# A change to a kernel

A Trainium2 kernel in Tile. Each change is traced through the code before it is run; then its result is given, and at the end why.

## The reference

~~~python
import jax, jax.numpy as jnp
from jax import lax
import numpy as np
D_MODEL = 1024
BATCH = 1
SEQ = 512
DEPTH = 2
CHUNK = 64
N_MIXERS = 2
N_A_LAYERS = (DEPTH + 1) // 2
N_B_LAYERS = DEPTH // 2
SGU_CHUNK = 2 * CHUNK
SGU_HALF = D_MODEL
SGU_GROUPS = 16
SGU_GROUP_DIM = SGU_HALF // SGU_GROUPS
RWKV_HEAD_DIM = 64
RWKV_HEADS = D_MODEL // RWKV_HEAD_DIM
DECAY_LORA = 64
AAA_LORA = 64
GATE_LORA = 160
GN_EPS = 64e-5
N_SHIFT_MIX = 6
FFN_DIM = 2816
CONV_WIDTH = 3
RMS_EPS = 1e-6
kernel_name = "hybrid_sgu_rwkv7_convffn_trunk"
def rms_norm(x, g):
    xf = x.astype(jnp.float32)
    y = xf * lax.rsqrt(jnp.mean(xf * xf, axis=-1, keepdims=True) + RMS_EPS)
    return (y * g.astype(jnp.float32)).astype(x.dtype)
def sgu_mixer(h, w_in, b_in, g_v, w_s, b_s, w_out):
    B, S, _ = h.shape
    z = jax.nn.gelu(h @ w_in + b_in, approximate=False)
    u, v = jnp.split(z, 2, axis=-1)
    v = rms_norm(v, g_v)
    n_blk = S // SGU_CHUNK
    v = v.reshape(B, n_blk, SGU_CHUNK, SGU_GROUPS, SGU_GROUP_DIM)
    causal = jnp.tril(jnp.ones((SGU_CHUNK, SGU_CHUNK), dtype=bool))
    w_causal = jnp.where(causal[None], w_s, 0)
    v = jnp.einsum('gts,bnsgc->bntgc', w_causal, v) + b_s.T[None, None, :, :, None]
    y = u * v.reshape(B, S, SGU_HALF)
    return y @ w_out
def token_shift(x):
    return jnp.pad(x, ((0, 0), (1, 0), (0, 0)))[:, :-1]
def wkv7_scan(r, w, k, v, a, b):
    B, S, H, N = r.shape
    def step(state, inp):
        r_t, w_t, k_t, v_t, a_t, b_t = inp
        sa = jnp.einsum('bhvk,bhk->bhv', state, a_t)
        state = (state * w_t[:, :, None, :]
                 + sa[..., None] * b_t[:, :, None, :]
                 + v_t[..., None] * k_t[:, :, None, :])
        y_t = jnp.einsum('bhvk,bhk->bhv', state, r_t)
        return state, y_t
    xs = tuple(jnp.swapaxes(t, 0, 1) for t in (r, w, k, v, a, b))
    s0 = jnp.zeros((B, H, N, N), jnp.float32)
    _, ys = lax.scan(step, s0, xs)
    return jnp.swapaxes(ys, 0, 1)
def rwkv7_mixer(h, mu, w_r, w_k, w_v, w_o, w0, w1, w2, a0, a1, a2,
                g1, g2, k_k, k_a, r_k, ln_w, ln_b):
    B, S, D = h.shape
    H, N = RWKV_HEADS, RWKV_HEAD_DIM
    f32 = jnp.float32
    xx = token_shift(h) - h
    xr = h + xx * mu[0]
    xw = h + xx * mu[1]
    xk = h + xx * mu[2]
    xv = h + xx * mu[3]
    xa = h + xx * mu[4]
    xg = h + xx * mu[5]
    r = xr @ w_r
    k = xk @ w_k
    v = xv @ w_v
    w = -jax.nn.softplus(-(w0 + jnp.tanh(xw @ w1) @ w2)) - 0.5
    a = jax.nn.sigmoid(a0 + (xa @ a1) @ a2)
    g = jax.nn.sigmoid(xg @ g1) @ g2
    def heads(t):
        return t.reshape(B, S, H, N).astype(f32)
    kk = heads(k * k_k)
    kk = kk * lax.rsqrt(jnp.maximum(jnp.sum(kk * kk, -1, keepdims=True), 1e-24))
    k = k * (1 + (a - 1) * k_a)
    r_h, k_h, v_h, a_h = heads(r), heads(k), heads(v), heads(a)
    decay = jnp.exp(-jnp.exp(heads(w)))
    y = wkv7_scan(r_h, decay, k_h, v_h, -kk, kk * a_h)
    mean = jnp.mean(y, -1, keepdims=True)
    var = jnp.mean(jnp.square(y - mean), -1, keepdims=True)
    y = ((y - mean) * lax.rsqrt(var + GN_EPS)).reshape(B, S, D)
    y = y * ln_w.astype(f32) + ln_b.astype(f32)
    bonus = jnp.sum(r_h * k_h * r_k.astype(f32), -1, keepdims=True) * v_h
    y = (y + bonus.reshape(B, S, D)).astype(h.dtype)
    return (y * g) @ w_o
def conv_ffn(h, w_up, conv_w, conv_b, w_down):
    S = h.shape[1]
    z = h @ w_up
    zp = jnp.pad(z, ((0, 0), (CONV_WIDTH - 1, 0), (0, 0)))
    z = sum(zp[:, j:j + S] * conv_w[j] for j in range(CONV_WIDTH)) + conv_b
    gate, val = jnp.split(z, 2, axis=-1)
    return (jax.nn.silu(gate) * val) @ w_down
def setup_inputs(seed: int = 0) -> dict:
    key = jax.random.key(seed)
    ks = iter(jax.random.split(key, 40))
    f32 = jnp.float32
    def nrm(shape, scale):
        return jax.random.normal(next(ks), shape, f32) * scale
    def gain(shape):
        return 1.0 + 0.05 * jax.random.normal(next(ks), shape, f32)
    D, NA, NB = D_MODEL, N_A_LAYERS, N_B_LAYERS
    H2, F2 = 2 * SGU_HALF, 2 * FFN_DIM
    return {
        "x": nrm((BATCH, SEQ, D), 1.0),
        "norm_mix_g": gain((DEPTH, D)),
        "norm_ffn_g": gain((DEPTH, D)),
        "norm_final_g": gain((D,)),
        "sgu_w_in": nrm((NA, D, H2), D ** -0.5),
        "sgu_b_in": nrm((NA, H2), 0.02),
        "sgu_g_v": gain((NA, SGU_HALF)),
        "sgu_w_s": nrm((NA, SGU_GROUPS, SGU_CHUNK, SGU_CHUNK), 0.5 * SGU_CHUNK ** -0.5),
        "sgu_b_s": gain((NA, SGU_GROUPS, SGU_CHUNK)),
        "sgu_w_out": nrm((NA, SGU_HALF, D), SGU_HALF ** -0.5),
        "rwkv_mu": jax.random.uniform(next(ks), (NB, N_SHIFT_MIX, D), f32),
        "rwkv_w_r": nrm((NB, D, D), D ** -0.5),
        "rwkv_w_k": nrm((NB, D, D), D ** -0.5),
        "rwkv_w_v": nrm((NB, D, D), D ** -0.5),
        "rwkv_w_o": nrm((NB, D, D), D ** -0.5),
        "rwkv_w0": jax.random.uniform(next(ks), (NB, D), f32, minval=-6.0, maxval=-1.0),
        "rwkv_w1": nrm((NB, D, DECAY_LORA), 0.1 * D ** -0.5),
        "rwkv_w2": nrm((NB, DECAY_LORA, D), 0.1 * DECAY_LORA ** -0.5),
        "rwkv_a0": nrm((NB, D), 0.1),
        "rwkv_a1": nrm((NB, D, AAA_LORA), 0.1 * D ** -0.5),
        "rwkv_a2": nrm((NB, AAA_LORA, D), 0.1 * AAA_LORA ** -0.5),
        "rwkv_g1": nrm((NB, D, GATE_LORA), D ** -0.5),
        "rwkv_g2": nrm((NB, GATE_LORA, D), GATE_LORA ** -0.5),
        "rwkv_k_k": 0.85 + 0.05 * jax.random.normal(next(ks), (NB, D), f32),
        "rwkv_k_a": gain((NB, D)),
        "rwkv_r_k": nrm((NB, RWKV_HEADS, RWKV_HEAD_DIM), 0.1),
        "rwkv_ln_w": gain((NB, D)),
        "rwkv_ln_b": nrm((NB, D), 0.02),
        "ffn_w_up": nrm((DEPTH, D, F2), D ** -0.5),
        "ffn_conv_w": nrm((DEPTH, CONV_WIDTH, F2), CONV_WIDTH ** -0.5),
        "ffn_conv_b": nrm((DEPTH, F2), 0.02),
        "ffn_w_down": nrm((DEPTH, FFN_DIM, D), FFN_DIM ** -0.5),
    }
def reference(x, norm_mix_g, norm_ffn_g, norm_final_g,
              sgu_w_in, sgu_b_in, sgu_g_v, sgu_w_s, sgu_b_s, sgu_w_out,
              rwkv_mu, rwkv_w_r, rwkv_w_k, rwkv_w_v, rwkv_w_o,
              rwkv_w0, rwkv_w1, rwkv_w2, rwkv_a0, rwkv_a1, rwkv_a2,
              rwkv_g1, rwkv_g2, rwkv_k_k, rwkv_k_a, rwkv_r_k, rwkv_ln_w, rwkv_ln_b,
              ffn_w_up, ffn_conv_w, ffn_conv_b, ffn_w_down):
    h = x
    for i in range(DEPTH):
        hn = rms_norm(h, norm_mix_g[i])
        j = i // N_MIXERS
        if i % N_MIXERS == 0:
            h = h + sgu_mixer(hn, sgu_w_in[j], sgu_b_in[j], sgu_g_v[j],
                              sgu_w_s[j], sgu_b_s[j], sgu_w_out[j])
        else:
            h = h + rwkv7_mixer(hn, rwkv_mu[j], rwkv_w_r[j], rwkv_w_k[j], rwkv_w_v[j], rwkv_w_o[j],
                                rwkv_w0[j], rwkv_w1[j], rwkv_w2[j],
                                rwkv_a0[j], rwkv_a1[j], rwkv_a2[j],
                                rwkv_g1[j], rwkv_g2[j], rwkv_k_k[j], rwkv_k_a[j], rwkv_r_k[j],
                                rwkv_ln_w[j], rwkv_ln_b[j])
        h = h + conv_ffn(rms_norm(h, norm_ffn_g[i]), ffn_w_up[i], ffn_conv_w[i],
                         ffn_conv_b[i], ffn_w_down[i])
    return rms_norm(h, norm_final_g)
_drawn_inputs = setup_inputs
def setup_inputs(seed=0):
    import zlib
    import numpy as np
    out = dict(_drawn_inputs(seed))
    spreads = {}
    factors = {'sgu_b_in': 3.023,
     'sgu_g_v': 4.26,
     'rwkv_w1': 8.0,
     'rwkv_w2': 8.0,
     'rwkv_a0': 3.486,
     'rwkv_a1': 8.0,
     'rwkv_a2': 8.0,
     'rwkv_ln_w': 2.834,
     'rwkv_ln_b': 8.0,
     'ffn_conv_b': 2.958}
    for name, (base, spread) in spreads.items():
        noise = np.random.default_rng([zlib.crc32(name.encode()), seed]).standard_normal(out[name].shape)
        drawn = base * np.exp(spread * noise) if base else spread * noise
        out[name] = __import__('jax').numpy.asarray(drawn.astype(out[name].dtype))
    for name, factor in factors.items():
        out[name] = (out[name] * factor).astype(out[name].dtype)
    return out
~~~

## The kernel

This version passes the check below. Parts that the changes do not touch are left out, as marked.

~~~python
import math
from contextlib import ExitStack
import numpy as np
import concourse.bacc as bacc
import concourse.bass as bass
import concourse.tile as tile
from concourse import mybir
from concourse.bass_utils import run_bass_kernel_spmd
F32 = mybir.dt.float32
F32R = mybir.dt.float32r
AF = mybir.ActivationFunctionType
ALU = mybir.AluOpType
AX = mybir.AxisListType
PSUM = bass.MemoryType.PSUM
DRAM = bass.MemoryType.DRAM
P = 128
D = 1024
KT = 8
T = 512
NF = 22
C = 64
NCH = T // C
RMS_EPS = 1e-6
# ... lines 24 to 30 stand in the diff
BT, SCAN = 1, 3
BANKS = ("mm", "aux", "e", "us")
PARTS = ("wk", "wv")
PARAMS = [
    ("norm_mix_g", 16), ("norm_ffn_g", 16), ("norm_final_g", 8), ("b_u", 8), ("mu", 48),
    ("w0", 8), ("a0", 8), ("k_k", 8), ("k_a", 8), ("r_k", 8), ("ln_w", 8), ("ln_b", 8),
    ("conv_w", 264), ("conv_b", 88),
# ... lines 38 to 46 left out
def constants():
    c = np.zeros((P, NCST), np.float32)
    i = np.arange(P)
    same = (i[:, None] // C) == (i[None, :] // C)
    c[:, 0:128] = np.eye(P)
    c[:, 128:256] = same
    c[:, 256:384] = np.eye(P) - same / C
    s, t = (i % C)[:, None], np.arange(C)[None, :]
    c[:, 384:448] = s < t
    c[:, 448:512] = s <= t
    c[:, 512:1024] = (np.arange(T) % C != 0)[None, :]
# ... lines 58 to 62 left out
def layout(inp):
    f = {k: np.asarray(v) for k, v in inp.items()}
    def cols(a):
        return a.reshape(-1, P).T
    def tile_m(w):
        k, m = w.shape
        return w.reshape(k // P, P, m // P, P).transpose(2, 1, 0, 3).reshape(m // P, P, (k // P) * P)
    def tile_k(w):
        n = w.shape[1] // 512
        return w.reshape(4, 2, P, n, 512).transpose(3, 0, 2, 1, 4).reshape(n, 4, P, 1024)
    a = {}
    a["xT"] = f["x"][0].T.reshape(KT, P, T)
# ... lines 75 to 78 left out
    a["ws"] = f["sgu_w_s"][0].transpose(2, 0, 1).reshape(P, 16 * P)
    a["bs"] = f["sgu_b_s"][0]
    a["bvg"] = np.stack([f["sgu_b_in"][0, D:], f["sgu_g_v"][0]])
    a["wup"] = np.stack([tile_m(f["ffn_w_up"][l]) for l in range(2)])
    a["wdn"] = np.stack([tile_m(f["ffn_w_down"][l]) for l in range(2)])
    wr = f["rwkv_w_r"][0]
    a["wra"] = tile_k(wr[:, :512])[0]
    a["wrb"] = tile_m(wr[:, 512:])
    a["wv"] = tile_m(f["rwkv_w_v"][0])
    a["wk"] = tile_m(f["rwkv_w_k"][0])
    a["wo"] = tile_m(f["rwkv_w_o"][0])
# ... lines 90 to 97 stand in the diff
        cols(f["norm_mix_g"]), cols(f["norm_ffn_g"]), cols(f["norm_final_g"]), cols(f["sgu_b_in"][0, :D]),
        cols(f["rwkv_mu"]), cols(f["rwkv_w0"]), cols(f["rwkv_a0"]), cols(f["rwkv_k_k"]), cols(f["rwkv_k_a"]),
        cols(f["rwkv_r_k"]), cols(f["rwkv_ln_w"]), cols(f["rwkv_ln_b"]),
        cols(f["ffn_conv_w"]), cols(f["ffn_conv_b"]),
    ]
    a["par"] = np.concatenate(par, axis=1)
    a["cst"] = constants()
    return {k: np.ascontiguousarray(v) for k, v in a.items()}
class Ahead:
    def __init__(self, loads):
        self.loads, self.got = list(loads), []
    def fetch(self):
        if self.loads and not self.got:
            self.got.append(self.loads.pop(0)())
    def take(self, ahead=True):
        self.fetch()
        w = self.got.pop()
        if ahead:
            self.fetch()
        return w
class Emit:
    def __init__(self, ctx, tc, A, out):
        self.tc, self.nc, self.A, self.out = tc, tc.nc, A, out
        nc = tc.nc
        self.gp = gp = ctx.enter_context(tc.tile_pool(name="gp", bufs=1))
        self.wp = ctx.enter_context(tc.tile_pool(name="wp", bufs=2))
        self.xr = ctx.enter_context(tc.tile_pool(name="xring", bufs=1))
        self.cst = gp.tile([P, NCST], F32, name="cst")
        self.par = gp.tile([P, NPAR], F32, name="par")
        self.hz = [gp.tile([P, T + 1], F32, name=f"h{k}") for k in range(KT)]
        self.h = [t[:, 1:] for t in self.hz]
        self.mhalf = gp.tile([P, 1], F32, name="mhalf")
        nc.gpsimd.memset(self.mhalf, -0.5)
        nc.scalar.activation(gp.tile([P, 1], F32, name="first"), self.mhalf, AF.Copy, scale=self.mhalf)
        nc.sync.dma_start(self.par[:, 0:NG], A["par"][:, 0:NG])
        for k in range(KT):
            nc.gpsimd.memset(self.hz[k][:, 0:1], 0.0)
            nc.sync.dma_start(self.h[k], A["xT"][k])
        nc.sync.dma_start(self.cst, A["cst"])
        nc.sync.dma_start(self.par[:, NG:], A["par"][:, NG:])
# ... lines 138 to 143 stand in the diff
        self.x = []
    def c(self, name, w, rows=slice(0, P)):
        return self.cst[rows, COFF[name]:COFF[name] + w]
    def p(self, name, j):
        o = POFF[name] + j
        return self.par[:, o:o + 1]
    def uid(self, s):
        self.n += 1
        return f"{s}_{self.n}"
    def acc(self, tag=None):
        if tag is None:
            self.turn = (self.turn + 1) % 4
            tag = BANKS[self.turn]
        return self.ps.tile([P, T], F32, tag=tag, bufs=2, name=self.uid(tag))
    def dense_steps(self, acc, w, xs, c0=0):
        k = 0
        while k < len(xs):
            n = self.ktiles
            self.dense(acc, w, xs[k:k + n], first=k == 0, last=k + n >= len(xs), c0=c0 + k * P)
            k += n
            yield
    def split(self, pool, src, shape, tag, bufs=None, scale=None, rows=None, lo_eng=None):
        nc = self.nc
        hi = pool.tile(shape, F32R, tag=tag + "h", bufs=bufs, name=self.uid(tag + "h"))
        lo = pool.tile(shape, F32R, tag=tag + "l", bufs=bufs, name=self.uid(tag + "l"))
        r = slice(0, P) if rows is None else slice(0, rows)
        n = src.shape[-1]
        if scale is None:
            nc.scalar.copy(hi[r, :n], src)
            (lo_eng or nc.vector).tensor_tensor(lo[r, :n], src, hi[r, :n].bitcast(F32), ALU.subtract)
        else:
            nc.scalar.activation(hi[r, :n], src, AF.Copy, scale=scale)
            nc.vector.scalar_tensor_tensor(lo[r, :n], src, scale, hi[r, :n].bitcast(F32), ALU.mult, ALU.subtract)
        return hi, lo
    def stack(self, out, x, x_hi_twice=True):
        hi, lo, h2 = (0, 32, 64) if x_hi_twice else (0, 64, 32)
        n = x.shape[-1]
        self.nc.scalar.copy(out[hi:hi + 32, :n], x)
        self.nc.scalar.copy(out[h2:h2 + 32, :n], x)
        self.nc.vector.tensor_tensor(out[lo:lo + 32, :n], x, out[hi:hi + 32, :n].bitcast(F32), ALU.subtract)
    def weights(self, src, n=1024, rows=P, part=512, lo_eng=None, cut=False):
        w = self.wp.tile([P, 1024], F32, tag="w32", bufs=2, name=self.uid("w32"))
        dst = w[:rows, :n]
        if len(src.shape) == 3:
            dst = dst.rearrange("p (m c) -> p m c", m=src.shape[1])
        for c in range(0, n, part) if cut else ():
            self.wq.dma_start(dst[:, c:c + part], src[:, c:c + part])
        if not cut:
            self.wq.dma_start(dst, src)
        return part, [self.split(self.wp, w[:rows, c:min(c + part, n)], [P, 512], "w", bufs=WB, rows=rows, lo_eng=lo_eng if c else None)
# ... lines 194 to 211 stand in the diff
        if whole:
            x = [self.wp.tile([P, 1024], F32, tag="w32", bufs=2, name=self.uid("w32")) for _ in range(2)]
            for i in range(2):
                self.wq.dma_start(x[i], d[:, i])
            return 1024, [tuple(t.bitcast(F32R) for t in x)]
        t = []
        for c in (0, 512):
            x = tuple(self.wp.tile([P, 512], F32R, tag=tag, bufs=WB, name=self.uid(tag)) for tag in ("wh", "wl"))
            for i in range(2):
# ... lines 221 to 226 stand in the diff
        i, o = divmod(c, part)
        return t[i][0][rows, o:o + n], t[i][1][rows, o:o + n]
    def mm3(self, acc, w, x, first, last):
        mm = self.nc.tensor.matmul
        (wh, wl), (xh, xl) = w, x
        mm(acc, wh, xh, start=first, stop=False)
        mm(acc, wh, xl, start=False, stop=False)
        mm(acc, wl, xh, start=False, stop=last)
    def dense(self, acc, w, xs, ncol=P, first=True, last=True, c0=0):
        for k, x in enumerate(xs):
            self.mm3(acc, self.wcols(w, c0 + k * ncol, ncol), x, first and k == 0, last and k == len(xs) - 1)
    def operand(self, src, scale=None, lo_eng=None):
        return self.split(self.xr, src, [P, T], "mx", bufs=10, scale=scale, lo_eng=lo_eng)
    def absorb(self, k, gain):
# ... lines 241 to 243 left out
        if gain is not None:
            self.x.append(self.operand(self.h[k], scale=self.p(*gain[:1], gain[1] + k)))
        if k == 0:
            self.ss = self.gp.tile([P, T], F32, tag="ss", bufs=1, name=self.uid("ss"))
            nc.scalar.activation(self.ss, self.h[k], AF.Square)
        else:
            self.sq = self.gp.tile([P, T], F32, tag="sq", bufs=2, name=self.uid("sq"))
            nc.scalar.activation(self.sq, self.h[k], AF.Square)
            if k < KT - 1:
                nc.gpsimd.tensor_tensor(self.ss, self.ss, self.sq, ALU.add)
    def rstd(self):
# ... lines 255 to 260 left out
        r = self.gp.tile([P, 4], F32, tag="rt", bufs=1, name=self.uid("rt"))
# ... lines 262 to 267 left out
        rb = self.gp.tile([P, T], F32, tag="rb", bufs=1, name=self.uid("rb"))
# ... lines 269 to 276 left out
    def prefetch(self):
        A, ph = self.A, self.next
        self.first = None
# ... lines 280 to 284 left out
    def derive(self):
        V = self.nc.vector
        dpar = self.gp.tile([P, 6, KT], F32, name="dpar")
        omu = self.gp.tile([P, 48], F32, name="omu")
        def pr(name, n=KT):
            return self.par[:, POFF[name]:POFF[name] + n]
        for i, (name, scale, bias) in enumerate((("w0", 0.5, 0.0), ("a0", 0.5, 0.0), ("k_k", -1.0, 0.0),
                                                 ("k_k", 0.5, 0.0), ("k_a", 0.5, 0.0), ("k_a", -0.5, 1.0))):
            V.tensor_scalar(dpar[:, i, :], pr(name), scale, bias, ALU.mult, ALU.add)
        V.tensor_scalar(omu, pr("mu", 48), -1.0, 1.0, ALU.mult, ALU.add)
        self.dpar, self.omu = dpar, omu
        self.mu, self.om = (t.rearrange("p (i k) -> p k i", k=KT) for t in (pr("mu", 48), omu))
    def lowrank_weights(self, src, n, scales):
        w32 = self.wp.tile([P, 1024], F32, tag="w32", bufs=2, name=self.uid("w32"))
        self.wq.dma_start(w32[:, 0:KT * n], src)
        wk = w32[:, 0:KT * n].rearrange("p (k j c) -> p k j c", k=KT, j=len(scales))
        for j, sc in enumerate(scales):
            self.nc.vector.tensor_tensor(wk[:, :, j], wk[:, :, j], sc.unsqueeze(2).to_broadcast([P, KT, n // len(scales)]),
                                         ALU.mult)
        return 512, [self.split(self.wp, w32[:, c:c + 512], [P, 512], "w", bufs=WB) for c in range(0, KT * n, 512)]
    def sgu(self, gain):
        nc, tc, A = self.nc, self.tc, self.A
        with ExitStack() as ctx:
            sp = ctx.enter_context(tc.tile_pool(name="sgu", bufs=1))
            bvg = sp.tile([P, 2, D], F32, name="bvg")
            bs = sp.tile([P, KT, P], F32, name="bs")
            ws = sp.tile([P, 16, P], F32, name="ws")
# ... lines 312 to 327 left out
            for hf in range(2):
                accs = [self.acc() for _ in range(4)]
# ... lines 330 to 359 left out
            rb = next(norm)
# ... lines 361 to 380 left out
                t = sp.tile([P, T], F32, tag="sg", bufs=2, name=self.uid("sg"))
# ... lines 382 to 393 left out
    def ffn(self, l, gain):
        nc, tc, A = self.nc, self.tc, self.A
        with ExitStack() as ctx:
            fp = ctx.enter_context(tc.tile_pool(name=f"ffn{l}", bufs=1))
# ... lines 398 to 403 left out
            parts = self.make_parts(fp) if self.next == "rwkv" else iter(())
            def cw(j, i):
                return self.p("conv_w", (l * 3 + j) * 44 + i)
            for j in range(NF):
                cv, accs = [], []
# ... lines 409 to 417 left out
                if j == 0:
                    rb = next(norm)
# ... lines 420 to 432 left out
            for m in range(KT):
                a = self.acc()
                if m == KT - 1 and self.next == "final":
                    ws = [self.weights(A["wdn"][l, m][:, k * P:min(k + 8, NF) * P], n=(min(k + 8, NF) - k) * P)
                          for k in (0, 8, 16)]
                    accs = [a, self.acc()]
                    outs = [self.output(hs) for hs in halves]
                    for hf, k0, kn in ((0, 0, 8), (1, 0, 8), (0, 8, 8), (0, 16, 6), (1, 8, 4), (1, 12, 4), (1, 16, 6)):
                        hs = halves[hf]
# ... lines 442 to 444 left out
                        self.dense(a, ws[k0 // 8], [(xh[:, hs], xl[:, hs]) for xh, xl in hid[k0:k0 + kn]],
                                   first=k0 == 0, last=k0 == 16, c0=k0 % 8 * P)
# ... lines 447 to 461 left out
    def output(self, hs):
        nc = self.nc
        n = T // 2
        sq = self.gp.tile([P, n], F32, tag="sq", bufs=2, name=self.uid("sq"))
# ... lines 466 to 472 left out
        r = self.gp.tile([P, 4], F32, tag="rt", bufs=1, name=self.uid("rt"))[:, 0:2]
# ... lines 474 to 478 left out
        rb = self.gp.tile([P, T], F32, tag="rb", bufs=1, name=self.uid("rb"))[:, 0:n]
        nc.scalar.copy(rb, z)
        yield
        out = self.out.rearrange("k p t -> p k t")
        for k in range(0, KT, 2):
            o = self.xr.tile([P, 2, n], F32, tag="mxh", bufs=10, name=self.uid("o"))
            for i in range(2):
                h = self.h[k + i][:, hs]
                if k == 4:
                    nc.scalar.activation(o[:, i], h, AF.Copy, scale=self.p("norm_final_g", k + i))
                    nc.gpsimd.tensor_tensor(o[:, i], o[:, i], rb, ALU.mult)
                else:
                    nc.vector.scalar_tensor_tensor(o[:, i], h, self.p("norm_final_g", k + i), rb, ALU.mult, ALU.mult)
            nc.sync.dma_start(out[:, k:k + 2, hs], o)
# ... lines 493 to 496 left out
    def rwkv(self, gain):
        nc, tc, A = self.nc, self.tc, self.A
        V, S, G = nc.vector, nc.scalar, nc.gpsimd
        with ExitStack() as ctx:
            r = self.r = type("Rwkv", (), {})()
            dp = r.dp = ctx.enter_context(tc.tile_pool(name="rdram", bufs=1, space=DRAM))
# ... lines 503 to 509 stand in the diff
            r.rt = [rp.tile([P, 4, T], F32, name=f"rt{g}") for g in range(2)]
            r.dq = lambda i, p: self.dpar[:, i, p:p + 1]
            r.ip = ctx.enter_context(tc.tile_pool(name="invert", bufs=1))
            pctx = ctx.enter_context(ExitStack())
            xp = pctx.enter_context(tc.tile_pool(name="mix", bufs=1))
            r.lr = [xp.tile([P, T], F32R, name=f"lr{i}") for i in range(2)]
            def mix(i, k):
                j = i * KT + k
                t = xp.tile([P, T], F32, tag="mt", bufs=2, name=self.uid("mt"))
                S.activation(t, self.hz[k][:, 0:T], AF.Copy, scale=self.p("mu", j))
                V.scalar_tensor_tensor(t, self.h[k], self.omu[:, j:j + 1], t, ALU.mult, ALU.add)
                return self.operand(t, lo_eng=(G, V)[k % 2])
            r.mix = mix
            with ExitStack() as actx:
                self.rwkv_first(r, actx.enter_context(tc.tile_pool(name="first", bufs=1)))
            self.rwkv_main(r, pctx, gain)
    def rwkv_first(self, r, ep):
        nc, A = self.nc, self.A
# ... lines 528 to 561 stand in the diff
            w = self.weights(A["wra"][kk])
            for j in range(2):
                k = 2 * kk + j
                nc.sync.dma_start(r.hd[k], self.h[k])
                V.scalar_tensor_tensor(self.h[k], self.h[k], self.p("norm_mix_g", KT + k), rb, ALU.mult, ALU.mult)
# ... lines 567 to 585 stand in the diff
            accs = [self.acc() for _ in range(2)]
            for k in range(KT):
                for j in range(2):
                    self.mm3(accs[j], self.wcols(ws[j], k * P, P), xs[k], k == 0, k == KT - 1)
                if m == 2:
                    while len(r.xk) < min(k + 3, KT):
                        r.xk.append(r.mix(2, len(r.xk)))
            for j in range(2):
                S.copy(r.rt[1][:, m + j, :], accs[j])
    def rwkv_main(self, r, ctx, gain):
        nc, tc, A = self.nc, self.tc, self.A
        V, S, G = nc.vector, nc.scalar, nc.gpsimd
        h0, h1 = slice(0, 64), slice(64, 128)
        H = (h0, h1)
        std, btd, vtd, rt, gc, dq = r.std, r.btd, r.vtd, r.rt, r.gc, r.dq
# ... lines 601 to 603 left out
        ep = ctx.enter_context(tc.tile_pool(name="pairs", bufs=1))
        def tile_(shape, tag, bufs):
            return ep.tile(shape, F32, tag=tag, bufs=bufs, name=self.uid(tag))
        def tmp(tag, bufs, w=W2):
            return tile_([P, w], tag, bufs)
# ... lines 609 to 612 left out
        ks, used, done, vdone = {}, set(), set(), set()
        l2 = []
        ti = [ip.tile([P, 4, NCH, C], F32, name=f"ti{g}") for g in range(2)]
        def second_factors(p):
            w32 = self.wp.tile([P, 1024], F32, tag="w32", bufs=2, name=self.uid("w32"))
            l2[:] = [ep.tile([P, 2 * P], F32R, tag=f"l2{i}", bufs=1, name=self.uid("l2")) for i in range(3)]
            for j in range(2):
                w = w32[:, 512 * j:512 * j + 2 * P]
                nc.sync.dma_start(w, A["l2"][j][:, P * p:P * p + 2 * P])
# ... lines 622 to 628 stand in the diff
                ks[m] = tmp("key", NKEY, T)
                S.copy(ks[m], a)
            for m in range(KT - 2):
                a = self.acc("mm")
                yield from self.dense_steps(a, load.take(), r.xk)
                yield from key(m, a)
                yield
            ws = [load.take(), load.take(False)]
            accs = [self.acc("mm") for _ in range(2)]
            xv = []
            for k in range(KT):
                for j in range(2):
                    self.mm3(accs[j], self.wcols(ws[j], k * P, P), r.xk[k], k == 0, k == KT - 1)
                while len(xv) < min(k + 3, KT):
                    xv.append(r.mix(3, len(xv)))
                if k == 4:
                    load.fetch()
                yield
            for j in range(2):
# ... lines 648 to 653 stand in the diff
                    next(late, None)
                for _ in late:
                    yield
                v = ip.tile([P, T], F32, tag="v", bufs=1, name=self.uid("v"))
# ... lines 658 to 663 stand in the diff
            q = self.acc("mm")
            for b in range(4):
                nc.tensor.matmul(q[:, b * P:(b + 1) * P], v[:, b * P:(b + 1) * P], self.c("center", P),
                                 start=True, stop=True)
            q4 = q.rearrange("p (b h f) -> p b h f", b=4, h=2)
            for hd in range(2):
                for par in range(2):
                    S.copy(vt[H[1 - hd], par::2, :], q4[H[par], :, hd, :])
            nc.sync.dma_start(vtd[:, :, m].rearrange("c p f -> p c f"), vt)
            yield
            while m not in done:
                yield
            wb = ip.tile([P, P], F32, tag="wb", bufs=1, name=self.uid("wb"))
            S.activation(wb, self.c("bones", P), AF.Copy, scale=self.p("r_k", m))
            q = self.acc("mm")
            nc.tensor.matmul(q, wb, rt[g][:, i, :], start=True, stop=True)
            b = rt[g][:, i, :]
            V.tensor_tensor(b, q, v, ALU.mult)
            S.activation(b, b, AF.Identity, bias=self.p("ln_b", m))
            vdone.add(m)
            yield
        def scratch(tag):
            return self.gp.tile([P, T], F32, tag=tag, bufs=2 if tag == "sq" else 1, name=self.uid(tag))
        def decay(p, u):
            k, w = ks[p], slice(p % 2 * P, (p % 2 + 1) * P)
            accs = [self.acc("e") for _ in range(2)]
# ... lines 690 to 701 left out
            sq = scratch("sq")
# ... lines 703 to 797 left out
        def invert(g):
# ... lines 799 to 832 left out
            for rows, cols in Q:
                S.copy(tg[rows, :, cols], y[rows])
            for i in range(2):
                for hf in range(2):
                    ps = self.acc("aux").rearrange("p (u t) -> p u t", t=32)
                    us = slice(16 * hf, 16 * hf + 16)
# ... lines 839 to 847 left out
                                                 tile_position=(b1.start, b0.start))
                    for hd in range(2):
                        b0, b1 = Q[2 * hd][0], Q[2 * hd + 1][0]
                        if i == 0:
                            S.copy(off[b1, us], ps[b1])
                        else:
# ... lines 854 to 863 stand in the diff
            self.wq.dma_start(w32[0:32, 512:], A["g2"][P:P + 32, cols])
            ws = ep.tile([P, 512], F32R, tag="gw", bufs=1, name=self.uid("gw"))
            self.stack(ws, w32[0:32, 512:], False)
# ... lines 867 to 872 stand in the diff
            for hd in range(2):
                o = P * (1 - hd)
                nc.sync.dma_start(st[H[hd], o:o + 12 * P], std[g][c, H[hd]].rearrange("p i t -> p (i t)"))
            for hd in range(2):
                nc.sync.dma_start(vu[H[1 - hd], hd], vtd[c, H[1 - hd], ps])
                if c == 0:
# ... lines 879 to 885 stand in the diff
            def ahead():
                for _ in range(2 if g == 1 and c < 2 else 1):
                    self.step(late)
            for c in range(NCH):
                last = c == NCH - 1
                if (g, c) not in chunks:
                    load(g, c)
                st, bt, vu = chunks.pop((g, c))
                if (g, c) != (1, NCH - 1):
                    load(g + last, (c + 1) % NCH)
                if c == 1:
                    with ExitStack() as behind:
                        for eng in (mybir.EngineType.DVE, mybir.EngineType.Activation):
                            behind.enter_context(tc.issue_after(self.last(eng)))
# ... lines 900 to 902 left out
                us = self.acc("us").rearrange("p (a i f) -> p a i f", a=2, i=4)
                e = self.acc("e").rearrange("p (a i f) -> p a i f", a=2, i=4)
# ... lines 905 to 938 left out
                for hd in range(2):
                    S.copy(y[H[c % 2], :, hd, :], e[H[hd], 0])
                ahead()
                yield
                if c % 2 == 1:
                    yield from late
                    late = finish(g, c // 2, y)
            left.append(late)
        def finish(g, b, y):
            y3 = y.rearrange("p i h f -> p (i h) f")
            ts = slice(b * P, (b + 1) * P)
            sq = tile_([P, 2 * 4, C], "ysq", 2)
            S.activation(sq, y3, AF.Square)
            yield
            ss, rs = tmp("gs", 2, 8), tmp("gr", 2, 8)
            V.tensor_reduce(ss, sq, AX.X, ALU.add)
            self.rsqrt(ep, rs, ss, 1.0 / C, GN_EPS)
            yield
            V.tensor_tensor(y3, y3, bc(rs, C), ALU.mult)
            yield
            q = self.acc("aux")
            for i in range(4):
                nc.tensor.transpose(q[:, i * P:(i + 1) * P], y[:, i].rearrange("p h f -> p (h f)"), self.c("ident", P))
            for i in range(4):
                o = rt[g][:, i, ts]
                V.scalar_tensor_tensor(o, q[:, i * P:(i + 1) * P], self.p("ln_w", 4 * g + i), o, ALU.mult, ALU.add)
# ... lines 965 to 973 stand in the diff
                    for j in range(2):
                        c = slice((i + j) * P, (i + j + 1) * P)
                        self.mm3(q[:, j], (wh[:, c], wl[:, c]), [x[:, hs] for x in sg[0:2]], True, False)
# ... lines 977 to 986 stand in the diff
        def project():
            def load(g, m):
                return self.weights(A["wo"][m:m + 2, :, 512 * g:512 * g + 512].rearrange("m p c -> p m c"), lo_eng=G)
            ws = Ahead([lambda g=g, m=m: load(g, m) for g in range(2) for m in range(0, KT, 2)] + [self.prefetch])
            def back(m):
                if m < KT:
                    nc.sync.dma_start(self.h[m], r.hd[m])
            for g in range(2):
                while g not in gated:
                    yield
                for m in range(KT):
# ... lines 998 to 1001 left out
                    if m % 2 == 0:
                        w = ws.take()
                    a = self.acc("mm")
                    yield from self.dense_steps(a, w, outs[g], c0=m % 2 * 512)
                    V.tensor_tensor(self.h[m], self.h[m], a, ALU.add)
                    if g == 1:
                        self.absorb(m, gain)
        def take(gen, n):
            for _ in range(n):
                if next(gen, self) is self:
                    return
                yield
        def until(gen, end):
            for _ in gen:
# ... lines 1016 to 1018 left out
        fill = projections()
        main = pairs()
        self.weave(until(main, lambda: 3 in done), None, fill, *RATES[0], ktiles=STEPS[0])
        inv = invert(0)
        for _ in take(inv, FIRST0):
            pass
        self.weave(until(main, lambda: KT - 2 in done), inv, fill, *RATES[1], ktiles=STEPS[1])
# ... lines 1026 to 1037 stand in the diff
            next(fill, None)
        self.weave(scan(0), inv, fill, *RATES[2], ktiles=STEPS[2])
        for _ in inv:
            pass
        for _ in fill:
            pass
        fill = project()
        self.weave(scan(1, left.pop()), None, fill, *RATES[3], ktiles=STEPS[3])
        self.weave(left.pop(), None, fill, *RATES[4], ktiles=STEPS[4])
        for _ in fill:
            pass
        ctx.close()
    def last(self, eng):
        return next(i for i in reversed(self.nc.cur_bb.bb.instructions) if i.engine == eng)
    def step(self, gen, engines=(mybir.EngineType.PE, mybir.EngineType.DVE)):
        with ExitStack() as ctx:
            for eng in engines:
                ctx.enter_context(self.tc.issue_after(self.last(eng)))
            next(gen, None)
    def weave(self, main, side, fill, rate, lag, side_rate=0.5, ktiles=2):
# ... lines 1058 to 1061 left out
        for _ in main:
# ... lines 1063 to 1078 left out
def emit(tc, A, out, phases=("sgu", "ffn0", "rwkv", "ffn1", "final")):
# ... lines 1080 to 1097 left out
def kernel(**inputs):
    arrays = layout(inputs)
    nc = bacc.Bacc("TRN2", target_bir_lowering=False, num_devices=1)
    A = {k: nc.dram_tensor(f"in_{k}", v.shape, mybir.dt.from_np(v.dtype), kind="ExternalInput").ap()
# ... lines 1102 to 1108 left out
~~~

## The check

Each version is built for the chip and then run in the instruction-level simulator with its race detector on. The run must end, and the outputs must be finite and agree with the reference within bounds. A version can fail by a data race, a semaphore race, a deadlock, NaN or inf, wrong values, a read of memory that it has not written, or a refusal by the build. The simulator fills memory that was never written with NaN and refuses most reads of bytes that still belong to an earlier tile. Tile gives a tile its slot at its first write; tiles of one tag take their slots in the order in which the code first writes them, while other ready work may be reordered; a deadlock over slots is found when the kernel is built.

## Change 1, to the kernel above

~~~diff
--- before.py
+++ after.py
@@ -24,7 +24,7 @@
 GN_EPS = 64e-5
 C1 = -0.5 * math.exp(-0.5)
 RATES = ((1.9, 2), (1.9, 6, 2.2), (0.8, 2, 1), (0.6, 2), (2, 2), (0.7, 6, 2.2))
-LEAD = 6
+LEAD, GATES = 6, 5
 WB = 4
 FIRST0, WAIT, STEPS = 1, 1, (2, 2, 2, 2, 2)
 NKEY = 3
@@ -90,8 +90,7 @@
     l1 = [f[n][0].reshape(KT, P, 64).transpose(1, 0, 2) for n in ("rwkv_w1", "rwkv_a1")]
     g1 = f["rwkv_g1"][0].reshape(KT, P, 160).transpose(1, 0, 2)
     a["l1"] = np.concatenate(l1, axis=2).reshape(P, 1024)
-    a["g1a"] = g1[:, :, :P].reshape(P, 1024)
-    a["g1b"] = np.concatenate([g1[:, :, P:], g1[:, :, P:]], axis=2).reshape(P, 512)
+    a["g1"] = np.concatenate([g1[:, :, :P].reshape(P, 1024), g1[:, :, P:].reshape(P, 256)], axis=1)
     a["l2"] = np.stack([np.concatenate([f[n][0], f[n][0]], axis=0) for n in ("rwkv_w2", "rwkv_a2")])
     a["g2"] = f["rwkv_g2"][0]
     par = [
@@ -138,6 +137,7 @@
         self.ps = ctx.enter_context(tc.tile_pool(name="ps", bufs=1, space=PSUM))
         dp = ctx.enter_context(tc.tile_pool(name="parts", bufs=1, space=DRAM))
         self.wd = {n: [dp.tile([P, 2, 1024], F32, name=f"{n}d{m}") for m in range(KT)] for n in PARTS}
+        self.gd = dp.tile([P, 2, 1280], F32, name="g1d")
         self.n = self.turn = 0
         self.wq = nc.scalar
         self.ktiles = 2
@@ -194,18 +194,19 @@
                       for c in range(0, n, part)]
     def make_parts(self, pool):
         nc = self.nc
-        at = [(n, m, slice(c, c + 512)) for n in PARTS for m in range(KT) for c in (0, 512)]
+        at = [(self.A[n][m], self.wd[n][m], slice(c, c + 512)) for n in PARTS for m in range(KT) for c in (0, 512)]
+        at += [(self.A["g1"], self.gd, slice(c, min(c + 512, 1280))) for c in (0, 512, 1024)]
         w = []
         for i in range(len(at) + 1):
             with self.tc.issue_after(self.last(mybir.EngineType.Activation)):
                 if i < len(at):
-                    n, m, c = at[i]
-                    w.append(pool.tile([P, 512], F32, tag="pw", bufs=2, name=self.uid("pw")))
-                    nc.sync.dma_start(w[i], self.A[n][m][:, c])
+                    src, _, c = at[i]
+                    w.append(pool.tile([P, 512], F32, tag="pw", bufs=2, name=self.uid("pw"))[:, 0:c.stop - c.start])
+                    nc.sync.dma_start(w[i], src[:, c])
                 if i:
-                    n, m, c = at[i - 1]
+                    _, dst, c = at[i - 1]
                     for j, x in enumerate(self.split(pool, w[i - 1], [P, 512], "pw", bufs=1)):
-                        nc.sync.dma_start(self.wd[n][m][:, j, c], x.bitcast(F32))
+                        nc.sync.dma_start(dst[:, j, c], x[:, 0:c.stop - c.start].bitcast(F32))
             yield
     def parts(self, n, m, whole):
         d = self.wd[n][m]
@@ -221,6 +222,13 @@
                 self.wq.dma_start(x[i].bitcast(F32), d[:, i, c:c + 512])
             t.append(x)
         return 512, t
+    def gate_parts(self):
+        t = [[self.wp.tile([P, 1024], F32, tag="w32", bufs=2, name=self.uid("w32")) for _ in range(2)],
+             [self.wp.tile([P, 512], F32R, tag=tag, bufs=WB, name=self.uid(tag)) for tag in ("wh", "wl")]]
+        for i in range(2):
+            self.wq.dma_start(t[0][i], self.gd[:, i, 0:1024])
+            self.wq.dma_start(t[1][i][:, 0:256].bitcast(F32), self.gd[:, i, 1024:])
+        return (1024, [tuple(x.bitcast(F32R) for x in t[0])]), (512, [tuple(t[1])])
     @staticmethod
     def wcols(w, c, n, rows=slice(None)):
         part, t = w
@@ -503,7 +511,6 @@
             r.hd = [dp.tile([P, T], F32, name=f"hd{p}") for p in range(KT)]
             r.std = [dp.tile([NCH, P, 4, 3 * P], F32, name=f"std{g}") for g in range(2)]
             r.btd = dp.tile([NCH, P, KT, 2, C], F32, name="btd")
-            r.sgd = dp.tile([3, P, T], F32, name="sgd")
             r.vtd = dp.tile([NCH, P, KT, C], F32, name="vtd")
             rp = ctx.enter_context(tc.tile_pool(name="rw", bufs=1))
             r.gc = rp.tile([P, KT, NCH], F32, name="gc")
@@ -528,34 +535,28 @@
         V, S, G = nc.vector, nc.scalar, nc.gpsimd
         hx = self.x
         mu, om = self.mu, self.om
-        r.sg = [ep.tile([P, T], F32R, name=f"sg{i}") for i in range(3)]
         def tmp(tag, bufs, w=T):
             return ep.tile([P, w], F32, tag=tag, bufs=bufs, name=self.uid(tag))
-        def lowrank(n, w):
-            a = self.acc()
-            self.dense(a[0:n], w, hx, ncol=n)
-            return a[0:n]
         w = self.lowrank_weights(A["l1"], P, [mu[:, :, i] for i in (1, 4)])
-        lw = [lowrank(P, self.first)]
+        lw = [self.acc() for _ in range(2)]
+        self.dense(lw[0], self.first, hx[:6], last=False)
         norm = self.rstd()
         next(norm)
-        lw.append(lowrank(P, w))
+        self.dense(lw[0], self.first, hx[6:], first=False, c0=6 * P)
+        self.dense(lw[1], w, hx[:4], last=False)
         rb = next(norm)
-        def shifted(now, before, n):
-            t, u = tmp("lt", 2), tmp("lu", 2, T + 1)
+        self.dense(lw[1], w, hx[4:], first=False, c0=4 * P)
+        def lowrank():
+            t, u = tmp("lt", 1), tmp("lu", 1, T + 1)
             G.memset(u[:, 0:1], 0.0)
-            V.tensor_tensor(t[0:n], now, rb[0:n], ALU.mult)
-            V.tensor_tensor(u[0:n, 1:], before, rb[0:n], ALU.mult)
-            G.tensor_tensor(t[0:n], t[0:n], u[0:n, 0:T], ALU.add)
-            return t
-        ga = [lowrank(P, self.lowrank_weights(A["g1a"], P, [f[:, :, 5]])) for f in (om, mu)]
-        gb = lowrank(64, self.lowrank_weights(A["g1b"], 64, [om[:, :, 5], mu[:, :, 5]]))
-        t = shifted(*lw, P)
-        S.activation(t[0:64], t[0:64], AF.Tanh)
-        for j, x in enumerate(r.lr):
-            hi, lo = slice(64 * j, 64 * j + 64), slice(64 - 64 * j, 128 - 64 * j)
-            S.copy(x[hi], t[hi])
-            V.tensor_tensor(x[lo], t[hi], x[hi].bitcast(F32), ALU.subtract)
+            V.tensor_tensor(t, lw[0], rb, ALU.mult)
+            V.tensor_tensor(u[:, 1:], lw[1], rb, ALU.mult)
+            G.tensor_tensor(t, t, u[:, 0:T], ALU.add)
+            S.activation(t[0:64], t[0:64], AF.Tanh)
+            for j, x in enumerate(r.lr):
+                hi, lo = slice(64 * j, 64 * j + 64), slice(64 - 64 * j, 128 - 64 * j)
+                S.copy(x[hi], t[hi])
+                V.tensor_tensor(x[lo], t[hi], x[hi].bitcast(F32), ALU.subtract)
         xs = []
         accs = [self.acc() for _ in range(4)]
         for kk in range(4):
@@ -567,19 +568,10 @@
                 xs.append(r.mix(0, k))
                 for m in range(4):
                     self.mm3(accs[m], self.wcols(w, j * 512 + m * P, P), xs[k], k == 0, k == KT - 1)
+            if kk == 1:
+                lowrank()
         for m in range(4):
             S.copy(r.rt[0][:, m, :], accs[m])
-        for i, (x, n) in enumerate(((ga, P), ((gb[0:32], gb[32:64]), 32))):
-            t = shifted(*x, n)[0:n]
-            S.activation(t, t, AF.Tanh, scale=0.5)
-            V.tensor_scalar(t, t, 0.5, 0.5, ALU.mult, ALU.add)
-            if i == 0:
-                S.copy(r.sg[0], t)
-                V.tensor_tensor(r.sg[1], t, r.sg[0].bitcast(F32), ALU.subtract)
-            else:
-                self.stack(r.sg[2], t)
-        for i, n in enumerate((P, P, 96)):
-            nc.sync.dma_start(r.sgd[i, 0:n], r.sg[i][0:n].bitcast(F32))
         r.xk = []
         for m in (0, 2):
             ws = [self.weights(A["wrb"][m + j]) for j in range(2)]
@@ -622,7 +614,10 @@
                 S.copy(l2[j], w)
                 V.tensor_tensor(l2[2][H[j]], w[H[j]], l2[j][H[j]].bitcast(F32), ALU.subtract)
         def projections():
-            load = Ahead([lambda n=n, m=m: self.parts(n, m, m % 3 == 2) for n in PARTS for m in range(KT)])
+            def loads(n, m):
+                return lambda: self.parts(n, m, m % 3 == 2)
+            load = Ahead([loads("wk", m) for m in range(KT)] + [loads("wv", m) for m in range(GATES)] + [self.gate_parts]
+                         + [loads("wv", m) for m in range(GATES, KT)])
             def key(m, a):
                 while m >= NKEY and m - NKEY not in used:
                     yield
@@ -648,6 +643,10 @@
                 yield from key(KT - 2 + j, accs[j])
             late = iter(())
             for m in range(KT):
+                if m == GATES:
+                    yield from late
+                    yield from gates(load.take())
+                    late = iter(())
                 a = self.acc("mm")
                 for _ in self.dense_steps(a, load.take(), xv):
                     yield
@@ -658,6 +657,32 @@
                 S.copy(v, a)
                 late = value(m, v)
             yield from late
+        def gates(ws):
+            while len(done) < KT:
+                yield
+            accs = [self.acc("mm")[0:n] for n in (P, 32)]
+            xs = [tuple(self.xr.tile([P, T], F32R, tag=t, bufs=10, name=self.uid(t)) for t in ("mxh", "mxl")) for _ in range(2)]
+            for k in range(KT):
+                j, x = 5 * KT + k, xs[k % 2]
+                t = scratch("sq")
+                S.activation(t, self.hz[k][:, 0:T], AF.Copy, scale=self.p("mu", j))
+                V.scalar_tensor_tensor(t, self.h[k], self.omu[:, j:j + 1], t, ALU.mult, ALU.add)
+                S.copy(x[0], t)
+                V.tensor_tensor(x[1], t, x[0].bitcast(F32), ALU.subtract)
+                for a, w, n in zip(accs, ws, (P, 32)):
+                    self.mm3(a, self.wcols(w, k * n, n), x, k == 0, k == KT - 1)
+                yield
+            for i, a in enumerate(accs):
+                t = scratch("sq")[0:(P, 32)[i]]
+                S.activation(t, a, AF.Tanh, scale=0.5)
+                V.tensor_scalar(t, t, 0.5, 0.5, ALU.mult, ALU.add)
+                if i == 0:
+                    S.copy(r.sg[0], t)
+                    V.tensor_tensor(r.sg[1], t, r.sg[0].bitcast(F32), ALU.subtract)
+                else:
+                    self.stack(r.sg[2], t)
+            vdone.add("gates")
+            yield
         def value(m, v):
             g, i = divmod(m, 4)
             vt = ip.tile([P, NCH, C], F32, tag="vt", bufs=1, name=self.uid("vt"))
@@ -854,10 +879,6 @@
                             S.copy(tg[b0, us, 32:64], ps[b0])
                     yield
         def gate_weights(g):
-            if not sg:
-                for i, n in enumerate((P, P, 96)):
-                    sg.append(ep.tile([P, T], F32R, name=f"sg{i}"))
-                    nc.sync.dma_start(sg[i][0:n].bitcast(F32), r.sgd[i, 0:n])
             cols = slice(512 * g, 512 * g + 512)
             w32 = self.wp.tile([P, 1024], F32, tag="w32", bufs=2, name=self.uid("w32"))
             self.wq.dma_start(w32[:, 0:512], A["g2"][0:P, cols])
@@ -867,6 +888,8 @@
             return (*self.split(ep, w32[:, 0:512], [P, 512], "gw", bufs=1), ws)
         chunks, outs, gated = {}, {}, set()
         def load(g, c):
+            while 4 * g + 3 not in vdone:
+                next(fill)
             ps = slice(4 * g, 4 * g + 4)
             st = tile_([P, 4 * 3 * P + P], "st", SCAN)
             bt, vu = tile_([P, 4, 2, C], "cbt", SCAN), tile_([P, 2, 4, C], "vu", SCAN)
@@ -879,7 +902,7 @@
                     G.memset(vu[H[hd], hd], 0.0)
             nc.sync.dma_start(bt, btd[c][:, ps])
             chunks[g, c] = st, bt, vu
-        left, sg = [], []
+        left = []
         def scan(g, late=iter(())):
             ih = [(i, hd) for i in range(4) for hd in range(2)]
             y = None
@@ -965,9 +988,12 @@
             if b % 2 == 1:
                 hs = slice((b - 1) * P, (b + 1) * P)
                 yield
-                if b == 1:
+                if b == 1 + 2 * (g == 0):
                     outs[g] = [tuple(self.xr.tile([P, T], F32R, tag=t, bufs=10, name=self.uid(t)) for t in ("mxh", "mxl"))
                                for _ in range(4)]
+                while "gates" not in vdone:
+                    next(fill)
+                sg = r.sg
                 wh, wl, ws = gw[g]
                 for i in (0, 2):
                     q = self.acc("aux").rearrange("p (j t) -> p j t", j=2)
@@ -977,10 +1003,12 @@
                         nc.tensor.matmul(q[:, j], ws[0:96, c], sg[2][0:96, hs], start=False, stop=True)
                     o = rt[g][:, i:i + 2, hs]
                     V.tensor_tensor(o, o, q, ALU.mult)
-                    for j in range(2):
-                        oh, ol = (x[:, hs] for x in outs[g][i + j])
-                        S.copy(oh, o[:, j])
-                        V.tensor_tensor(ol, o[:, j], oh.bitcast(F32), ALU.subtract)
+                    cs = hs if g == 1 else slice(0, T)
+                    for j in range(2) if g == 1 or b == 3 else ():
+                        o = rt[g][:, i + j, cs]
+                        oh, ol = (x[:, cs] for x in outs[g][i + j])
+                        S.copy(oh, o)
+                        V.tensor_tensor(ol, o, oh.bitcast(F32), ALU.subtract)
                 if b == 3:
                     gated.add(g)
             yield
@@ -1026,12 +1054,11 @@
         self.weave(main, inv, fill, *RATES[5], ktiles=STEPS[1])
         for _ in inv:
             pass
-        while 3 not in vdone:
-            next(fill)
         ctx.close()
         ep = ctx.enter_context(tc.tile_pool(name="scan", bufs=1))
         inv = invert(1)
         gw = {}
+        r.sg = [ep.tile([P, T], F32R, name=f"sg{i}") for i in range(3)]
         load(0, 0)
         next(inv)
         for _ in range(LEAD):
~~~

### Trace

1. Hunks in order.
- Constants: `GATES = 5`.
- `layout`: `g1a`, `g1b` become `g1` [128, 1280], columns k*128+c, then 1024+k*32+c.
- `__init__`: DRAM tile `gd` [128, 2, 1280].
- `make_parts`: 35 entries instead of 32, the last 256 wide; tags `pw`, `pwh`, `pwl`.
- `gate_parts`: two `w32` tiles, one `wh`, one `wl`, loaded from `gd`.
- `rwkv`: `r.sgd` removed.
- `rwkv_first`: gate work removed; `lw` dense split around `rstd`; `lowrank()` moved to kk == 1; `lt`, `lu` at bufs 1; PSUM rotation changes.
- `projections`: `gate_parts` queued between wv4 and wv5; `gates` runs at m == 5.
- `gates`: two "mm" accumulators, two mxh/mxl pairs, `sq` scratch, writes `r.sg`.
- `gate_weights`: reload of `sg` removed.
- scan `load`: drives `fill` until `4*g+3` is in `vdone`.
- `finish`: `outs[0]` made at b == 3; drives `fill` until "gates".
- Main: the `while 3 not in vdone` loop removed; `r.sg` made in the scan pool.

2. `make_parts`: is all of `gd` written? The slices are 0:512, 512:1024, 1024:1280. For the last, `split` takes `n = 256`, and the store sends `x[:, 0:256]`, the written part only. Entry i-1 is stored at step i, so the generator needs 36 steps where it needed 33. The last store, columns 1024:1280, comes at step 36. The lines of `ffn` that step `parts` are left out. `NF = 22` gives 44 half trips and `KT` 8 more, so the printed loops leave room for 36 steps, though the number actually taken is not printed.

3. `rwkv_first`, PSUM rotation. `acc()` cycles four tags of two slots each. `lw` takes two. The body of `rstd` is left out; `output` shows a `z` broadcast, so it takes some number r of accumulators. Then `accs` takes four. `lw[0]` and `lw[1]` are released at `lowrank()` after kk == 1. With r ≤ 2 the whole set is 2+r+4 ≤ 8 consecutive allocations, at most two per tag. The accumulators that share a tag with `lw` use the second slot. With r = 3, `accs[3]` would be allocation 9 and need `lw[0]`'s slot. It would wait for `lowrank`, which reads only `lw` and `rb` and needs no kk matmul, so the wait can be met. The old code held `lw`, `ga` (2) and `gb` with `ga`, `gb` live past four `accs`, which is a tighter load than the new one.

4. Split dense: `hx[:6]` with `last=False`, then `hx[6:]` with `first=False, c0=6*P` reads columns 768:1024, correct for k = 6, 7. `lw[1]` gets c0 = 512 for k = 4..7. `rstd`'s matmuls land between them in other tiles, and two live tiles hold different banks. The Trainium skill, "PSUM — Partial Sum Buffer", states that a first matmul clears written-bits only in its own bank, so the open groups keep theirs. `self.first` (two wh/wl pairs) and `w` (two) make 4 = `WB`; `wra[0]` waits for `lw[0]` to end, which needs only `hx`.

5. `lowrank()` reads `rb` and no `self.h`, so the in-place normalisation of `h` does not touch it. `rb` (bufs 1) stays live through the kk loop as before. `u[:, 0]` is zeroed and `u[:, 1:]` written before `u[:, 0:T]` is read. Each V op has one PSUM input.

6. mxh/mxl ring of 10. In `rwkv_first`, `hx` now ends earlier. In `projections`, `xv` holds 8 slots until wv7 ends. `gates` takes 2 more, 10 in all, rewritten by k parity, and Tile orders each rewrite after the matmuls that read the previous value. `outs[0]` at b == 1 would have needed 4 further slots. It is now written only at b == 3 (`range(2) if g == 1 or b == 3`), over `slice(0, T)`. By then `load(1, 0)`, issued at c = 7, has driven `fill` until 7 is in `vdone`, and `finish(0, 3)` runs later as `left.pop()`. Columns 0:256 were gated at b == 1 and 256:512 at b == 3, just before the copy. For g == 1, `outs[1]` comes at b == 1 beside `outs[0]`: 8 slots. For g == 0 the rebinding of `o` inside the j loop is harmless, since `o` is reset for each i.

7. `w32` (2 slots). wv parts with m % 3 == 2 are whole: wv2 and wv5. Taking wv4 (non-whole, two wh/wl pairs) prefetches `gate_parts`, which takes both `w32` slots and one pair: 3 of 4 pairs. Could `second_factors` or `gate_weights` ask for `w32` while the gate matmuls are traced later? That delays the later tile until `gates` finishes. `gates` needs `h`, `sq`, "mm" and the ring pairs; it waits for `len(done) == KT` only at trace time. If `pairs` still needed `second_factors` after the prefetch, `decay`'s `sq` writes would come ahead of the `sq` writes in `gates` and close a cycle. How far `fill` gets during `pairs` is bounded by `value`: `while m not in done`, drained by `for _ in late` before `v` is written. Taking wv4 needs `value(2)` complete, so `done` holds at least 0..2. `second_factors(p)` loads two pairs at a time, so a late call could fall behind it. The calling lines are left out. The removed `while 3 not in vdone` shows that `fill` could still be short of `value(3)` when `pairs` ended, which suggests m = 4 comes at or after that end. wv5's whole load waits for the gate matmuls on the ACT queue; the build orders that wait.

8. "mm" slots: at m == 5, `yield from late` finishes `value(4)`, so both slots are free for `gates`' `accs`. `project` starts only after `fill` is drained.

9. Does `gates` read normalised `h`? `back(m)` lives in `project`, after `fill` ends, so `hz` still holds the normalised values with column 0 zero. Mix index `5*KT+k` matches `mu[5]`. `wcols(ws[0], k*128, 128)` with part 1024 and `wcols(ws[1], k*32, 32)` up to 256 stay inside the loaded columns. sigmoid = 0.5 + 0.5·tanh(x/2) holds. `stack` writes rows 0:96, the rows `finish` reads; its V op takes both inputs from partition 0.

10. `r.sg` before first use: after `ctx.close()` it is made ahead of `load(0, 0)`. `gates` cannot pass its wait until `done` is full, and even then its first `r.sg` write is 8 yields away; the end of `main` and the drain of `inv` do not step `fill` that far on the printed lines. `fill` uses `ep` only in `key`, and `value` uses `ip`, so closing the pairs pool is safe. `fill` last uses `r.mix`'s pool before the v loop. The `fill` in `finish` is rebound to `project()` only after "gates" is in `vdone`. SBUF does not grow: the scan pool held `sg` before.

11. Weighing. The printed lines close ring, bank, shape and ordering questions. Two open points rest on left-out lines: the step count of `parts` (an unwritten `gd` tail if short) and the `w32` order against `second_factors` (a slot deadlock). The riskiest new access is the write of `outs[0]` against the full ring, closed by `b == 1 + 2 * (g == 0)` together with `while 4 * g + 3 not in vdone`. The forecast is a pass, with the unwritten read next most likely.

Verdict before the run: it passes the check (chance of passing: 62 in 100).

### Result

The version passed the check.

## Why change 1 passed

A near version produced NaN or inf:

~~~text
NonfiniteError: vtd_4381 has 4096 nan elements, 25%
~~~

From that version to this one:

~~~diff
--- before.py
+++ after.py
@@ -889,4 +889,6 @@
         chunks, outs, gated = {}, {}, set()
         def load(g, c):
+            while 4 * g + 3 not in vdone:
+                next(fill)
             ps = slice(4 * g, 4 * g + 4)
             st = tile_([P, 4 * 3 * P + P], "st", SCAN)
@@ -1053,6 +1055,4 @@
         for _ in inv:
             pass
-        while 3 not in vdone:
-            next(fill)
         ctx.close()
         ep = ctx.enter_context(tc.tile_pool(name="scan", bufs=1))
~~~

The riskiest place is the DRAM tile `vtd`. `value(m, v)` writes one pair with `nc.sync.dma_start(vtd[:, :, m]...)`, and `load(g, c)` reads pairs `4*g` to `4*g+3`. Tile derives dependencies from the accesses traced so far, so a read traced before its writer gets no wait. The deciding rule is in the code: `while 4 * g + 3 not in vdone: next(fill)` traces `value(4g+3)`, and every earlier `value`, ahead of the read. `vdone.add(m)` stands after the store.

The near version lacks that guard and has only `while 3 not in vdone`, which covers group 0. `load(1, 0)` is issued at c = 7 of `scan(0)`, and `gates` adds nine yields to `fill` at m == 5. The message fits: one read `vtd[c, H[1 - hd], ps]` holds 64 × 4 × 64 = 16384 elements, and 4096 is 25%, one pair of four. It is likely pair 7, the last one written; the message does not name it. The earlier kernel had the same group-0 loop and no `gates`, so `fill` likely reached `value(7)` in time through the weave rate alone. On a chip the read would return stale HBM bytes (not run).

The trace in hindsight. Step 6 decided it, noting that `load(1, 0)` at c = 7 drives `fill` until 7 is in `vdone`. It credited the guard only with freeing mxh/mxl slots; no step named the `vtd` read that the guard orders behind its store.

Step 3 is wrong that with r = 3 `accs[3]` would need `lw[0]`'s slot: allocation 5, one of `rstd`'s, has the same tag and serves only to make `rb`, which `accs[3]`'s first matmul already waits for, so that slot is the one it can take. Step 5 says each V op has one PSUM input; the two subtractions into `x[lo]` have none.

Steps 2, 3, 7 and 10 rested on left-out lines. The result settles their doubts for the simulator: `parts` gets its 36 steps, no PSUM or `w32` deadlock arises, and `r.sg` exists before `gates` writes it.

To carry over. When a change adds steps to a generator that is woven with another, check each DRAM scratch read: its writer must come earlier in trace order for every group, and an explicit guard ensures that whatever the stepping rate.
